# A change to a kernel

A Trainium2 kernel in Tile for eight cores. Each change is traced through the code before it is run; then its result is given, and at the end why.

## The inputs

From the reference program:

~~~python
D_MODEL = 1024
BATCH = 1
SEQ = 1024
DEPTH = 1
HEAD_DIM = 64
N_HEADS = D_MODEL // HEAD_DIM
N_FOX_HEADS = N_HEADS // 2
N_SB_HEADS = N_HEADS - N_FOX_HEADS
FOX_WIDTH = N_FOX_HEADS * HEAD_DIM
SB_WIDTH = N_SB_HEADS * HEAD_DIM
MIX_WIDTH = FOX_WIDTH + SB_WIDTH
IN_COLS = 3 * FOX_WIDTH + N_FOX_HEADS + 3 * SB_WIDTH
D_FF = ((8 * D_MODEL // 3 + 127) // 128) * 128
CONV_WIDTH = 3
BLOCK_Q = 128
EPS = 1e-6
kernel_name = "hybrid_fox_stickbreaking_convffn"
_drawn_inputs = setup_float32
def setup_float32(seed: int = 0) -> dict:
    key = jax.random.key(0)
    ks = jax.random.split(key, 13)
    f32 = jnp.float32
    x = jax.random.normal(ks[0], (BATCH, SEQ, D_MODEL), f32)
    attn_norm_g = 1.0 + 0.05 * jax.random.normal(ks[1], (DEPTH, D_MODEL), f32)
    w_in = jax.random.normal(ks[2], (DEPTH, D_MODEL, IN_COLS), f32) * D_MODEL ** -0.5
    forget_bias = (jnp.linspace(1.0, 6.0, N_FOX_HEADS, dtype=f32)[None, :]
                   + 0.1 * jax.random.normal(ks[3], (DEPTH, N_FOX_HEADS), f32))
    fox_out_g = 1.0 + 0.05 * jax.random.normal(ks[4], (DEPTH, FOX_WIDTH), f32)
    sb_out_g = 1.0 + 0.05 * jax.random.normal(ks[5], (DEPTH, SB_WIDTH), f32)
    w_out = jax.random.normal(ks[6], (DEPTH, MIX_WIDTH, D_MODEL), f32) * MIX_WIDTH ** -0.5
    ffn_norm_g = 1.0 + 0.05 * jax.random.normal(ks[7], (DEPTH, D_MODEL), f32)
    w_up = jax.random.normal(ks[8], (DEPTH, D_MODEL, 2 * D_FF), f32) * D_MODEL ** -0.5
    conv_w = jax.random.normal(ks[9], (DEPTH, CONV_WIDTH, 2 * D_FF), f32) * CONV_WIDTH ** -0.5
    conv_b = 0.02 * jax.random.normal(ks[10], (DEPTH, 2 * D_FF), f32)
    w_down = jax.random.normal(ks[11], (DEPTH, D_FF, D_MODEL), f32) * D_FF ** -0.5
    final_norm_g = 1.0 + 0.05 * jax.random.normal(ks[12], (D_MODEL,), f32)
    return {"x": x, "attn_norm_g": attn_norm_g, "w_in": w_in, "forget_bias": forget_bias,
            "fox_out_g": fox_out_g, "sb_out_g": sb_out_g, "w_out": w_out,
            "ffn_norm_g": ffn_norm_g, "w_up": w_up, "conv_w": conv_w, "conv_b": conv_b,
            "w_down": w_down, "final_norm_g": final_norm_g}
def setup_float32(seed=0):
    import zlib
    import numpy as np
    out = dict(_drawn_inputs(seed))
    spreads = {}
    factors = {'conv_b': 5.135}
    for name, (base, spread) in spreads.items():
        noise = np.random.default_rng([zlib.crc32(name.encode()), seed]).standard_normal(out[name].shape)
        drawn = base * np.exp(spread * noise) if base else spread * noise
        out[name] = __import__('jax').numpy.asarray(drawn.astype(out[name].dtype))
    for name, factor in factors.items():
        out[name] = (out[name] * factor).astype(out[name].dtype)
    return out
def setup_inputs():
    return {k: jnp.asarray(v).astype(jnp.bfloat16) for k, v in setup_float32(0).items()}
~~~

## The kernel

This version passes the check below.

~~~python
from contextlib import ExitStack
from concourse import bass, mybir
from concourse.replica_groups import get_cc_xor_peer_info
BF = mybir.dt.bfloat16
F32 = mybir.dt.float32
ALU = mybir.AluOpType
ACT = mybir.ActivationFunctionType
AXX = mybir.AxisListType.X
CORES = ("core_a", "core_b", "hbm")
EPS = 1e-6
NEG = -1.0e30
UPG = ((0, 6), (6, 6), (12, 5), (17, 5))
def input_shard_spec():
    return {"forget_bias": (None, CORES)}
def kernel(tc, ins, outs):
    nc = tc.nc
    out = outs[0]
    x = ins["x"]
    w_in = ins["w_in"]
    w_out = ins["w_out"]
    w_up = ins["w_up"]
    w_down = ins["w_down"]
    pid = nc.partition_id()
    grp = [list(range(8))]
    with (
        tc.sbuf_pool(name="cst", bufs=1) as cst,
        tc.sbuf_pool(name="wts", bufs=1) as wts,
        tc.sbuf_pool(name="wk", bufs=2) as wk,
        ExitStack() as es_at,
        ExitStack() as es_ps2,
    ):
        es_ps = ExitStack()
        ps = es_ps.enter_context(tc.psum_pool(name="ps", bufs=5))
        po = es_ps.enter_context(tc.psum_pool(name="po", bufs=3))
        at = es_at.enter_context(tc.sbuf_pool(name="at", bufs=1))
        es_x = ExitStack()
        es_spp = ExitStack()
        xp = es_x.enter_context(tc.sbuf_pool(name="xp", bufs=1))
        nc.scalar.preload_act_table_set("softplus")
        win = at.tile([128, 8, 386], BF, name="win")
        wf8 = at.tile([128, 8, 8], BF, name="wf8")
        xall = xp.tile([128, 9, 1024], BF, name="xall")
        xs = [xall[:, b + 1, :] for b in range(8)]
        wv = w_in[0].rearrange("(c p) f -> p c f", p=128)
        rows = cst.tile([32, 128], BF, name="rows")
        nc.scalar.dma_start(out=rows[0:8, :], in_=ins["attn_norm_g"][0].rearrange("(c p) -> c p", p=128))
        nc.scalar.dma_start(out=rows[8:16, :], in_=ins["ffn_norm_g"][0].rearrange("(c p) -> c p", p=128))
        nc.scalar.dma_start(out=rows[16:24, 0:64], in_=ins["fox_out_g"][0].rearrange("(c p) -> c p", p=64))
        nc.scalar.dma_start(out=rows[16:24, 64:128], in_=ins["sb_out_g"][0].rearrange("(c p) -> c p", p=64))
        def load_win(i0, i1):
            for i, off in list(enumerate((0, 1544, 512, 2056, 1024, 2568)))[i0:i1]:
                nc.sync.dma_start(out=win[:, :, i * 64:(i + 1) * 64], in_=wv[:, :, bass.ds(pid * 64 + off, 64)])
        for b in range(4):
            nc.sync.dma_start(out=xs[b], in_=x[0, b * 128:(b + 1) * 128, :])
        load_win(0, 6)
        nc.sync.dma_start(out=wf8[:], in_=wv[:, :, 1536:1544])
        for b in range(4, 8):
            nc.sync.dma_start(out=xs[b], in_=x[0, b * 128:(b + 1) * 128, :])
        fb = cst.tile([128, 1], BF, name="fb")
        nc.sync.dma_start(out=fb[:], in_=ins["forget_bias"][0:1, 0:1].to_broadcast([128, 1]))
        crow = cst.tile([44, 4, 128], BF, name="crow")
        for k in range(3):
            nc.sync.dma_start(out=crow[:, k, :], in_=ins["conv_w"][0, k].rearrange("(c p) -> c p", p=128))
        nc.sync.dma_start(out=crow[:, 3, :], in_=ins["conv_b"][0].rearrange("(c p) -> c p", p=128))
        gfin = cst.tile([128, 1024], BF, name="gfin")
        nc.sync.dma_start(out=gfin[:], in_=ins["final_norm_g"].rearrange("(o f) -> o f", o=1).to_broadcast([128, 1024]))
        wo = wts.tile([128, 8, 1024], BF, name="wo")
        nc.sync.dma_start(out=wo[0:64, :, :], in_=w_out[0, 0:512, :].rearrange("(c p) f -> p c f", p=64))
        nc.sync.dma_start(out=wo[64:128, :, :], in_=w_out[0, 512:1024, :].rearrange("(c p) f -> p c f", p=64))
        uv = w_up[0].rearrange("(c p) f -> p c f", p=128)
        wup = []
        for g, (t0, nt) in enumerate(UPG):
            wg = wts.tile([128, 8, 2, nt * 128], BF, name=f"wup{g}")
            wup.append(wg)
        def load_wup(g):
            t0, nt = UPG[g]
            for h in range(2):
                c0 = h * 2816 + t0 * 128
                nc.sync.dma_start(out=wup[g][:, :, h, :], in_=uv[:, :, c0:c0 + nt * 128])
        load_wup(0)
        load_wup(1)
        def tri(name, dt, fill_on, fill_off, base, rowmul, colmul, op=ALU.is_ge):
            t = cst.tile([128, 128], dt, name=name)
            nc.gpsimd.memset(t[:], fill_on)
            nc.gpsimd.affine_select(out=t[:], in_=t[:], pattern=[[colmul, 128]], compare_op=op,
                                    fill=fill_off, base=base, channel_multiplier=rowmul)
            return t
        ident = tri("ident", BF, 1.0, 0.0, 0, 1, -1, ALU.is_equal)
        epsc = cst.tile([128, 1], F32, name="epsc")
        nc.gpsimd.memset(epsc[:], EPS)
        mhalf = cst.tile([128, 8], F32, name="mhalf")
        nc.gpsimd.memset(mhalf[:], -0.5)
        msb = tri("msb", BF, 0.0, NEG, -1, -1, 1)
        mfT = tri("mfT", BF, 0.0, NEG, 0, -1, 1)
        mfq = tri("mfq", BF, 0.0, NEG, 0, 1, -1)
        ntri = tri("ntri", BF, -1.0, 0.0, 0, 1, -1)
        utri = tri("utri", F32, 1.0, 0.0, 0, -1, 1)
        onesf = cst.tile([128, 128], F32, name="onesf")
        nc.gpsimd.memset(onesf[:], 1.0)
        ones = cst.tile([128, 128], BF, name="ones")
        nc.gpsimd.memset(ones[:], 1.0)
        nones = cst.tile([128, 128], BF, name="nones")
        nc.gpsimd.memset(nones[:], -1.0)
        xT = at.tile([128, 8, 1024], BF, name="xT")
        qf = at.tile([97, 1024], BF, name="qf")
        kf = at.tile([97, 1024], BF, name="kf")
        qs = at.tile([128, 1024], BF, name="qs")
        ks = at.tile([128, 1024], BF, name="ks")
        zz = cst.tile([128, 512], BF, name="zz")
        nc.vector.memset(zz[:], 0.0)
        nc.vector.memset(qf[64:97, :], 0.0)
        nc.vector.memset(qf[64:67, :], 1.0)
        nc.vector.memset(kf[64:97, :], 0.0)
        nc.vector.memset(kf[96:97, :], 1.0)
        nc.vector.memset(qs[0:64, :], 0.0)
        nc.vector.memset(ks[0:64, :], 0.0)
        vv = at.tile([128, 8, 130], BF, name="vv")
        nc.vector.memset(vv[:], 1.0)
        oq = at.tile([128, 8, 128], BF, name="oq")
        pt = ps.tile([128, 1024], BF, name="pt", tag="s")
        nc.tensor.transpose(pt[:, 0:24], rows[0:24, :], ident[0:24, 0:24])
        gcol = cst.tile([128, 24], F32, name="gcol")
        nc.vector.tensor_copy(gcol[:], pt[:, 0:24])
        ss = cst.tile([128, 8], F32, name="ss")
        rr = cst.tile([128, 8], F32, name="rr")
        lsp = cst.tile([128, 8], F32, name="lsp")
        lpre = cst.tile([128, 8], F32, name="lpre")
        nc.vector.memset(lpre[:, 0:1], 0.0)
        nfb = cst.tile([128, 1], F32, name="nfb")
        xo = at.tile([128, 1024], BF, name="xo")
        xh = at.tile([128, 1024], BF, name="xh")
        nmx = cst.tile([128, 8, 2], F32, name="nmx")
        def tiles(n):
            return [(c, min(n, c + 4)) for c in range(0, n, 4)]
        def zmat(i, kb, dst, last):
            nc.tensor.matmul(dst, lhsT=ks[:, kb * 128:(kb + 1) * 128], rhs=qs[:, i * 128:(i + 1) * 128],
                             start=True, stop=last and kb < i)
            if kb == i:
                nc.tensor.matmul(dst, lhsT=ident[:], rhs=msb[:], start=False, stop=last)
        sps, sss = {}, {}
        pool_of = {}
        def scale_win(c0, c1, j0=0, j1=8):
            for j in range(j0, j1):
                nc.vector.tensor_scalar(win[:, j, c0:c1], win[:, j, c0:c1], gcol[:, j:j + 1], None, ALU.mult)
        xn = {}
        def norm(b):
            sq = wk.tile([128, 1024], BF, name="sq", bufs=1)
            nc.scalar.activation(sq[:], xs[b], ACT.Square, scale=1.0 / 32, accum_out=ss[:, b:b + 1])
            nc.gpsimd.tensor_tensor(rr[:, b:b + 1], ss[:, b:b + 1], epsc[:], ALU.add)
            nc.gpsimd.tensor_tensor(rr[:, b:b + 1], rr[:, b:b + 1], mhalf[:, 0:1], ALU.pow)
        def scale_x(b):
            xn[b] = xp.tile([128, 1024], BF, name="xn", bufs=3)
            nc.vector.tensor_scalar(xn[b][:], xs[b], rr[:, b:b + 1], None, ALU.mult)
        def xpose(b):
            pt = ps.tile([128, 8, 128], BF, name="pt", tag="s")
            for j in range(8):
                nc.tensor.transpose(pt[:, j, :], xn[b][:, j * 128:(j + 1) * 128], ident[:])
            return pt
        def xpose_out(b, pt, eng):
            dst = xT[:, :, b * 128:(b + 1) * 128]
            if eng is nc.scalar:
                nc.scalar.copy(dst, pt[:])
            else:
                nc.vector.tensor_copy(dst, pt[:])
        def proj_mm(h, t):
            pq = ps.tile([128, 512], F32, name="pq", tag="s")
            for j in range(8):
                nc.tensor.matmul(pq[:], lhsT=win[:, j, t * 128:(t + 1) * 128],
                                 rhs=xT[:, j, 512 * h:512 + 512 * h], start=j == 0, stop=j == 7)
            return pq
        def proj_out(h, t, pq, eng, part):
            cs = slice(512 * h, 512 * h + 512)
            df, ds, mul = (qf, qs, 0.125) if t == 0 else (kf, ks, 1.0)
            dst, src = (ds[64:128, cs], pq[64:128, :]) if part else (df[0:64, cs], pq[0:64, :])
            if eng is nc.scalar:
                nc.scalar.activation(dst, src, ACT.Copy, scale=mul)
            else:
                nc.vector.tensor_scalar(dst, src, mul, None, ALU.mult)
        def proj_v(h):
            for b2 in range(2):
                pv = ps.tile([128, 2, 256], F32, name="pv", tag="s")
                bb = 4 * h + 2 * b2
                for b in range(2):
                    for j in range(8):
                        nc.tensor.matmul(pv[:, b, 0:129], lhsT=xT[:, j, 128 * (bb + b):128 + 128 * (bb + b)],
                                         rhs=win[:, j, 256:385], start=j == 0, stop=j == 7)
                nc.scalar.activation(lsp[:, bb:bb + 2], pv[:, :, 128], ACT.Softplus, bias=nfb[:], scale=-1.0)
                vo = vv[:, bb:bb + 2, :].rearrange("p b (g f) -> p b g f", g=2)[:, :, :, 0:64]
                nc.vector.tensor_copy(vo, pv[:, :, 0:128].rearrange("p b (g f) -> p b g f", g=2))
        def gate_sum():
            for i in range(7):
                nc.vector.tensor_tensor(lpre[:, i + 1:i + 2], lpre[:, i:i + 1], lsp[:, i:i + 1], ALU.add)
            pg = po.tile([128, 512], F32, name="pg", tag="o")
            nc.tensor.matmul(pg[:, 0:8], lhsT=utri[:], rhs=lsp[:], start=True, stop=False)
            nc.tensor.matmul(pg[:, 0:8], lhsT=onesf[:], rhs=lpre[:], start=False, stop=True)
            G = cst.tile([128, 8], F32, name="G")
            nc.vector.tensor_copy(G[:], pg[:, 0:8])
            for t in range(3):
                nc.vector.tensor_copy(stg[:, :, 64 + t], G[:])
                if t < 2:
                    nc.vector.tensor_tensor(G[:], G[:], stg[:, :, 64 + t], ALU.subtract)
        def gate_row(h):
            prow = po.tile([128, 512], F32, name="prow", tag="o")
            for i in range(4):
                nc.tensor.matmul(prow[0:97, i * 128:(i + 1) * 128], lhsT=stg[:, 4 * h + i, :], rhs=ident[:], start=True, stop=True)
            nc.vector.tensor_copy(kf[64:67, 512 * h:512 * h + 512], prow[64:67, :])
        def sb_softplus(i):
            sp = (wts if i < 4 else spp).tile([128, i + 1, 128], BF, name=f"sp{i}")
            for a, e in tiles(i + 1):
                z = ps.tile([128, 4, 128], F32, name="z", tag="s")
                for kb in range(a, e):
                    zmat(i, kb, z[:, kb - a, :], True)
                nc.scalar.activation(sp[:, a:e, :], z[:, 0:e - a, :], ACT.Softplus)
            sps[i] = sp
            if i >= 2:
                sx = (wts if i < 4 else spp).tile([128, i - 1, 128], BF, name=f"sx{i}")
                for kb in range(i - 2, -1, -1):
                    prev = sp[:, i, :] if kb == i - 2 else sx[:, kb + 1, :]
                    nc.gpsimd.tensor_tensor(sx[:, kb, :], prev, sp[:, kb + 1, :], ALU.add)
                sss[i] = sx
        def fox_max(i):
            qsl = slice(i * 128, (i + 1) * 128)
            tl = tiles(i + 1)
            for k, (a, e) in enumerate(tl):
                S = ps.tile([128, 512], F32, name="S", tag="s")
                w = (e - a) * 128
                nc.tensor.matmul(S[:, 0:w], lhsT=qf[0:67, qsl], rhs=kf[0:67, a * 128:e * 128], start=True, stop=e <= i)
                if e > i:
                    nc.tensor.matmul(S[:, w - 128:w], lhsT=ident[:], rhs=mfq[:], start=False, stop=True)
                nc.vector.tensor_reduce(nmx[:, i, k:k + 1], S[:, 0:w], AXX, ALU.max)
            if len(tl) == 2:
                nc.vector.tensor_tensor(nmx[:, i, 0:1], nmx[:, i, 0:1], nmx[:, i, 1:2], ALU.max)
            nc.vector.tensor_scalar(stg[:, i, 96:97], nmx[:, i, 0:1], -1.0, None, ALU.mult)
        def max_row(h):
            pm = po.tile([128, 512], F32, name="pm", tag="o")
            for i in range(4):
                nc.tensor.matmul(pm[0:97, i * 128:(i + 1) * 128], lhsT=stg[:, 4 * h + i, :], rhs=ident[:], start=True, stop=True)
            nc.scalar.copy(qf[96:97, 512 * h:512 * h + 512], pm[96:97, :])
        es_m = ExitStack()
        es_m.enter_context(tc.manual_schedule(engines={mybir.EngineType.PE, mybir.EngineType.Activation, mybir.EngineType.DVE, mybir.EngineType.Pool}))
        warm = po.tile([128, 512], F32, name="warm", tag="o")
        def keep_warm(n):
            for _ in range(n):
                nc.tensor.matmul(warm[:], lhsT=zz[:, 0:128], rhs=zz[:], start=True, stop=True)
        pts = {}
        keep_warm(10)
        norm(0)
        norm(1)
        scale_x(0)
        pts[0] = xpose(0)
        keep_warm(1)
        norm(2)
        scale_x(1)
        pts[1] = xpose(1)
        keep_warm(1)
        xpose_out(0, pts[0], nc.vector)
        norm(3)
        scale_x(2)
        pts[2] = xpose(2)
        keep_warm(1)
        xpose_out(1, pts[1], nc.vector)
        scale_x(3)
        pts[3] = xpose(3)
        keep_warm(3)
        xpose_out(2, pts[2], nc.vector)
        bones = cst.tile([128, 128], BF, name="bones")
        nc.gpsimd.memset(bones[:], 0.0)
        nc.gpsimd.memset(bones[0:64, 0:64], 1.0)
        nc.gpsimd.memset(bones[64:128, 64:128], 1.0)
        nc.gpsimd.memset(xall[96:128, 0, :], 0.0)
        stg = at.tile([128, 8, 97], BF, name="stg")
        nc.gpsimd.memset(stg[:], 0.0)
        send = wts.tile([128, 8, 130], BF, name="send")
        nc.gpsimd.memset(send[:, 0, 0:2], 0.0)
        scale_win(0, 256, 0, 2)
        xpose_out(3, pts[3], nc.vector)
        scale_win(0, 256, 2, 8)
        norm(4)
        norm(5)
        q0 = proj_mm(0, 0)
        k0 = proj_mm(0, 1)
        nc.vector.tensor_copy(win[:, :, 384:385], wf8[:, :, bass.ds(pid, 1)])
        scale_win(256, 385)
        proj_out(0, 0, q0, nc.vector, 0)
        proj_out(0, 0, q0, nc.vector, 1)
        scale_x(4)
        scale_x(5)
        norm(6)
        norm(7)
        nc.gpsimd.tensor_copy(xo[:], xall[:, bass.ds(pid + 1, 1), :])
        nc.gpsimd.tensor_copy(xh[96:128, :], xall[96:128, bass.ds(pid, 1), :])
        proj_out(0, 1, k0, nc.vector, 0)
        proj_out(0, 1, k0, nc.vector, 1)
        scale_x(6)
        scale_x(7)
        nc.vector.tensor_scalar(nfb[:], fb[:], -1.0, None, ALU.mult)
        for b in range(4, 6):
            pts[b] = xpose(b)
            xpose_out(b, pts[b], nc.vector if b % 2 == 0 else nc.scalar)
        proj_v(0)
        for b in range(6, 8):
            pts[b] = xpose(b)
            xpose_out(b, pts[b], nc.vector if b % 2 == 0 else nc.scalar)
        for i in range(4):
            sb_softplus(i)
        proj_v(1)
        q1 = proj_mm(1, 0)
        gate_sum()
        proj_out(1, 0, q1, nc.vector, 0)
        proj_out(1, 0, q1, nc.scalar, 1)
        k1 = proj_mm(1, 1)
        gate_row(0)
        gate_row(1)
        proj_out(1, 1, k1, nc.scalar, 1)
        proj_out(1, 1, k1, nc.vector, 0)
        es_x.close()
        spp = es_spp.enter_context(tc.sbuf_pool(name="spp", bufs=1, reuse_waits="tile"))
        for i in range(4):
            fox_max(i)
        sb_softplus(7)
        sb_softplus(6)
        fox_max(7)
        sb_softplus(5)
        sb_softplus(4)
        nc.scalar.preload_act_table_set("natural_log_exp_and_others")
        def sb_weights(i):
            W = spp.tile([128, 8, 128], BF, name="W", bufs=3)
            for a, e in tiles(i + 1):
                z = ps.tile([128, 4, 128], F32, name="z", tag="s")
                for kb in range(a, e):
                    d = z[:, kb - a, :]
                    zmat(i, kb, d, False)
                    if kb < i:
                        nx = sps[i][:, i, :] if kb == i - 1 else sss[i][:, kb, :]
                        nc.tensor.matmul(d, lhsT=nones[:], rhs=nx, start=False, stop=False)
                    nc.tensor.matmul(d, lhsT=ntri[:], rhs=sps[i][:, kb, :], start=False, stop=True)
                nc.scalar.activation(W[:, a:e, :], z[:, 0:e - a, :], ACT.Exp)
            return W
        def fox_weights(i):
            P = spp.tile([128, 8, 128], BF, name="P", bufs=3)
            for a, e in tiles(i + 1):
                ST = ps.tile([128, 4, 128], F32, name="ST", tag="s")
                for kb in range(a, e):
                    d = ST[:, kb - a, :]
                    nc.tensor.matmul(d, lhsT=kf[:, kb * 128:(kb + 1) * 128], rhs=qf[:, i * 128:(i + 1) * 128],
                                     start=True, stop=kb < i)
                    if kb == i:
                        nc.tensor.matmul(d, lhsT=ident[:], rhs=mfT[:], start=False, stop=True)
                nc.scalar.activation(P[:, a:e, :], ST[:, 0:e - a, :], ACT.Exp)
            return P
        def values(fox, i, wts_):
            O = po.tile([128, 128], F32, name="O", tag="o")
            v0, n = (0, 65) if fox else (65, 64)
            for kb in range(i + 1):
                nc.tensor.matmul(O[:, 0:n], lhsT=wts_[:, kb, :], rhs=vv[:, kb, v0:v0 + n], start=kb == 0, stop=kb == i)
            if fox:
                rc = wk.tile([128, 1], F32, name="rc")
                nc.vector.reciprocal(rc[:], O[:, 64:65])
                nc.vector.tensor_scalar(oq[:, i, 0:64], O[:, 0:64], rc[:], None, ALU.mult)
            else:
                nc.vector.tensor_copy(oq[:, i, 64:128], O[:, 0:64])
        def ship(i):
            pt = ps.tile([128, 128], BF, name="pto", tag="s")
            nc.tensor.transpose(pt[:], oq[:, i, :], ident[:])
            nc.scalar.copy(send[:, i, 2:130], pt[:])
            if i < 7:
                nc.scalar.copy(send[:, i + 1, 0:2], pt[:, 126:128])
        def wo_scale(eng, c):
            eng.tensor_scalar(wo[:, c, :], wo[:, c, :], gcol[:, 16 + c:17 + c], None, ALU.mult)
        def own_x():
            for j0, src, lo in ((2, xo, 0), (0, xh, 96)):
                pt = ps.tile([128, 8, 128], BF, name="pt", tag="s")
                n = 128 - lo
                for j in range(8):
                    nc.tensor.transpose(pt[:, j, 0:n], src[lo:128, j * 128:(j + 1) * 128], ident[lo:128, lo:128])
                w = 128 if lo == 0 else 2
                nc.vector.tensor_copy(xown[:, :, j0:j0 + w], pt[:, :, n - w:n])
        xown = wts.tile([128, 8, 130], BF, name="xown")
        order = ("S6", "W7", "S5", "W6", "M0", "S4", "W5", "C", "W4", "C", "W3", "C", "M1", "C", "G", "P3", "W2", "P7", "P2", "X", "W1",
                 "P6", "W0", "Y", "P5", "P4", "P1", "P0")
        ccol = cst.tile([128, 4, 44], F32, name="ccol")
        def conv_cols():
            pc = ps.tile([128, 1024], BF, name="pc", tag="s")
            for k in range(4):
                nc.tensor.transpose(pc[:, k * 64:k * 64 + 44], crow[:, k, :], ident[0:44, 0:44])
            nc.vector.tensor_copy(ccol[:], pc[:, 0:256].rearrange("p (k f) -> p k f", f=64)[:, :, 0:44])
        pend = []
        shipq = []
        nwo = 4
        def flush(nv, ns):
            while len(shipq) > ns:
                ship(shipq.pop(0))
            while len(pend) > nv:
                p = pend.pop(0)
                values(*p)
                if p[0]:
                    shipq.append(p[1])
        for it in order:
            kind = it[0]
            if kind == "S":
                fox_max(int(it[1]))
            elif kind == "G":
                for c in range(4, 8):
                    wo_scale(nc.gpsimd, c)
            elif kind == "X":
                own_x()
            elif kind == "Y":
                conv_cols()
            elif kind == "M":
                max_row(int(it[1]))
            elif kind == "C":
                nwo -= 1
                wo_scale(nc.vector, nwo)
            else:
                i = int(it[1])
                pend.append((kind == "P", i, sb_weights(i) if kind == "W" else fox_weights(i)))
                flush(2, 1)
        flush(1, 1)
        flush(0, 1)
        keep_warm(1)
        flush(0, 0)
        es_m.close()
        es_spp.close()
        es_at.close()
        es_ps.close()
        ps = es_ps2.enter_context(tc.psum_pool(name="ps2", bufs=6, reuse_waits="tile"))
        po = es_ps2.enter_context(tc.psum_pool(name="po2", bufs=2, reuse_waits="tile"))
        lt = es_at.enter_context(tc.sbuf_pool(name="lt", bufs=1, reuse_waits="tile"))
        wdn = lt.tile([128, 22, 1024], BF, name="wdn")
        oT = wts.tile([128, 8, 130], BF, name="oT")
        with tc.collective(replica_groups=grp, shared_outs=[oT[:]], sems=1) as cc:
            inc = cc.remote_dma_broadcast_einops(oT[:], send[:], remote_sem=cc.sems[0], rearrange="R p S f -> S p R f")
            cc.wait_inc(cc.sems[0], inc, acquire=[oT[:]])
        for g in (2, 3):
            nc.vector.tensor_copy(wup[g][0:1, 0, :, 0:1], oT[0:1, 0, 0:2].unsqueeze(2))
            load_wup(g)
        for j0, j1 in ((0, 6), (6, 12), (12, 17), (17, 22)):
            nc.vector.tensor_copy(wdn[0:1, j0, 0:1], oT[0:1, 0, 0:1])
            nc.sync.dma_start(out=wdn[:, j0:j1, :],
                              in_=w_down[0, j0 * 128:j1 * 128, :].rearrange("(c p) f -> p c f", p=128))
        pxs = []
        for g in range(4):
            px = ps.tile([128, 2, 256], F32, name="px", tag="s")
            nc.tensor.matmul(px[:, :, 0:130], lhsT=ident[:], rhs=xown[:, 2 * g:2 * g + 2, :], start=True, stop=False)
            pxs.append(px)
        warm = po.tile([128, 512], F32, name="warm2", tag="o")
        for _ in range(2):
            nc.tensor.matmul(warm[:], lhsT=zz[:, 0:128], rhs=zz[:], start=True, stop=True)
        sqo = lt.tile([128, 8, 130], BF, name="sqo", tag="ta")
        nc.vector.tensor_tensor(sqo[:, 0:4, :], oT[:, 0:4, :], oT[:, 0:4, :], ALU.mult)
        nc.scalar.activation(sqo[:, 4:8, :], oT[:, 4:8, :], ACT.Square)
        pss = po.tile([128, 512], F32, name="pss", tag="o")
        for c in range(8):
            nc.tensor.matmul(pss[:, 0:130], lhsT=bones[:], rhs=sqo[:, c, :], start=c == 0, stop=c == 7)
        for _ in range(4):
            nc.tensor.matmul(warm[:], lhsT=zz[:, 0:128], rhs=zz[:], start=True, stop=True)
        ro = cst.tile([128, 130], F32, name="ro")
        nc.scalar.activation(ro[:], pss[:, 0:130], ACT.Ln, bias=epsc[:], scale=1.0 / 512)
        nc.scalar.activation(ro[:], ro[:], ACT.Exp, scale=-0.5)
        on = lt.tile([128, 8, 130], BF, name="on", tag="tb")
        for c0, c1, eng in ((0, 2, nc.vector), (6, 8, nc.gpsimd), (2, 4, nc.vector), (4, 6, nc.vector)):
            eng.tensor_tensor(on[:, c0:c1, :], oT[:, c0:c1, :], ro[:].unsqueeze(1).to_broadcast([128, c1 - c0, 130]), ALU.mult)
        x2 = lt.tile([128, 8, 130], F32, name="x2")
        x2g = lt.tile([128, 8, 130], F32, name="x2g")
        x2b = lt.tile([128, 8, 130], BF, name="x2b", tag="tb")
        sq2 = lt.tile([128, 8, 130], BF, name="sq2")
        for g in range(4):
            gs = slice(2 * g, 2 * g + 2)
            px = pxs[g]
            for t in range(2):
                d = 2 * g + t
                for c in range(8):
                    nc.tensor.matmul(px[:, t, 0:130], lhsT=wo[:, c, d * 128:(d + 1) * 128], rhs=on[:, c, :],
                                     start=False, stop=t == 1 and c == 7)
            nc.scalar.activation(sq2[:, gs, :], px[:, :, 0:130], ACT.Square)
            for t in range(2):
                d = 2 * g + t
                nc.vector.tensor_scalar(x2g[:, d, :], px[:, t, 0:130], gcol[:, 8 + d:9 + d], None, ALU.mult)
            if g < 3:
                nc.scalar.copy(x2[:, gs, :], px[:, :, 0:130])
        pss2 = po.tile([128, 512], F32, name="pss2", tag="o")
        for c in range(8):
            nc.tensor.matmul(pss2[:, 0:130], lhsT=ones[:], rhs=sq2[:, c, :], start=c == 0, stop=c == 7)
        r2 = cst.tile([128, 130], F32, name="r2")
        nc.scalar.activation(r2[:], pss2[:, 0:130], ACT.Ln, bias=epsc[:], scale=1.0 / 1024)
        lastx = nc.scalar.activation(r2[:], r2[:], ACT.Exp, scale=-0.5)
        with tc.issue_after(lastx.ins):
            nc.scalar.preload_act_table_set("silu_and_others")
        nc.vector.tensor_copy(x2[:, 6:8, :], pxs[3][:, :, 0:130])
        h2 = lt.tile([128, 8, 130], BF, name="h2", tag="ta")
        for c0, c1, eng in ((0, 2, nc.vector), (6, 8, nc.gpsimd), (2, 4, nc.vector), (4, 6, nc.vector)):
            eng.tensor_tensor(h2[:, c0:c1, :], x2g[:, c0:c1, :], r2[:].unsqueeze(1).to_broadcast([128, c1 - c0, 130]), ALU.mult)
        nc.gpsimd.tensor_copy(x2b[:], x2[:])
        aT = lt.tile([128, 22, 128], BF, name="aT")
        for j in range(22):
            g = 0 if j < 6 else 1 if j < 12 else 2 if j < 17 else 3
            jj = j - UPG[g][0]
            pu = ps.tile([128, 2, 256], F32, name="pu", tag="s")
            us = []
            for t in range(2):
                for c in range(8):
                    nc.tensor.matmul(pu[:, t, 0:130], lhsT=wup[g][:, c, t, jj * 128:(jj + 1) * 128], rhs=h2[:, c, :],
                                     start=c == 0, stop=c == 7)
                ch = t * 22 + j
                u0 = wk.tile([128, 128], F32, name=f"u0{t}", bufs=3)
                nc.scalar.activation(u0[:], pu[:, t, 2:130], ACT.Identity, bias=ccol[:, 3, ch:ch + 1], scale=ccol[:, 2, ch:ch + 1])
                u1 = wk.tile([128, 128], F32, name=f"u1{t}", bufs=3)
                nc.vector.scalar_tensor_tensor(u1[:], pu[:, t, 1:129], ccol[:, 1, ch:ch + 1], u0[:], ALU.mult, ALU.add)
                u2 = wk.tile([128, 128], BF, name=f"u2{t}", bufs=3)
                if t == 1 and j % 3 == 1:
                    v0 = wk.tile([128, 128], F32, name="v0", bufs=2)
                    nc.scalar.activation(v0[:], pu[:, t, 0:128], ACT.Copy, scale=ccol[:, 0, ch:ch + 1])
                    nc.gpsimd.tensor_tensor(u2[:], v0[:], u1[:], ALU.add)
                else:
                    nc.vector.scalar_tensor_tensor(u2[:], pu[:, t, 0:128], ccol[:, 0, ch:ch + 1], u1[:], ALU.mult, ALU.add)
                us.append(u2)
            sg = wk.tile([128, 128], BF, name="sg", bufs=3)
            nc.scalar.activation(sg[:], us[0][:], ACT.Silu)
            nc.gpsimd.tensor_tensor(aT[:, j, :], sg[:], us[1][:], ALU.mult)
        pys = []
        for t in range(2):
            py = ps.tile([128, 512], F32, name="py", tag="s")
            pys.append(py)
            for j in range(22):
                nc.tensor.matmul(py[:], lhsT=aT[:, j, :], rhs=wdn[:, j, t * 512:(t + 1) * 512],
                                 start=j == 0, stop=False)
            for d in range(4):
                nc.tensor.matmul(py[:, d * 128:(d + 1) * 128], lhsT=x2b[:, 4 * t + d, 2:130], rhs=ident[:],
                                 start=False, stop=d == 3)
        fss = cst.tile([128, 2], F32, name="fss")
        fr = cst.tile([128, 1], F32, name="fr")
        for t in range(2):
            sq = wk.tile([128, 1024], BF, name="sq", bufs=1)
            nc.scalar.activation(sq[:, 0:512], pys[t][:], ACT.Square, scale=1.0 / 32, accum_out=fss[:, t:t + 1])
            if t == 0:
                nc.vector.tensor_scalar(fss[:, 0:1], fss[:, 0:1], EPS, None, ALU.add)
        nc.vector.tensor_tensor(fr[:], fss[:, 0:1], fss[:, 1:2], ALU.add)
        nc.gpsimd.tensor_tensor(fr[:], fr[:], mhalf[:, 0:1], ALU.pow)
        yo = lt.tile([128, 1024], BF, name="yo")
        yt = lt.tile([128, 512], BF, name="yt")
        nc.scalar.activation(yt[:], pys[1][:], ACT.Copy, scale=fr[:])
        nc.vector.scalar_tensor_tensor(yo[:, 0:512], pys[0][:], fr[:], gfin[:, 0:512], ALU.mult, ALU.mult)
        nc.vector.tensor_tensor(yo[:, 512:1024], yt[:], gfin[:, 512:1024], ALU.mult)
        flat = wup[0][:].rearrange("p a b f -> p (a b f)")
        every = [flat[:, t * 4096:(t + 1) * 4096].rearrange("p (r f) -> p r f", r=8) for t in range(2)]
        with tc.collective(replica_groups=grp, shared_outs=every, sems=2) as cc:
            for arm in tc.SwitchCoreId([mybir.EngineType.Pool]):
                r = arm.logical % 8
                peer = get_cc_xor_peer_info(arm.logical, r, node_id_4=arm.node_id_4)
                for t in range(2):
                    cc.remote_dma(every[t][:, r, :], yo[:, t * 512:(t + 1) * 512], remote_sem=cc.sems[t], pid=peer.peer_pid,
                                  routing_id=peer.peer_routing_id, dma_engine_mask=peer.peer_dma_mask)
                if r == 0:
                    base = arm.logical - r
                    for t in range(2):
                        tot = sum(bin(get_cc_xor_peer_info(base + k, k, node_id_4=arm.node_id_4).peer_dma_mask).count("1")
                                  for k in range(8))
                        cc.wait_inc(cc.sems[t], tot, acquire=[every[t]])
        ov = out[0].rearrange("(r p) f -> p r f", p=128)
        for t in range(2):
            nc.sync.dma_start(out=ov[:, :, t * 512:(t + 1) * 512], in_=every[t])
~~~

## The check

Each version is built for the chip and then run in the instruction-level simulator with its race detector on. The run must end, and the outputs must be finite and agree with the reference within bounds. A version can fail by a data race, a semaphore race, a deadlock, NaN or inf, wrong values, a read of memory that it has not written, or a refusal by the build. The simulator fills memory that was never written with NaN and refuses most reads of bytes that still belong to an earlier tile. Tile gives a tile its slot at its first write; tiles of one tag take their slots in the order in which the code first writes them, while other ready work may be reordered; a deadlock over slots is found when the kernel is built.

## Change 1, to the kernel above

~~~diff
--- before.py
+++ after.py
@@ -112,8 +112,6 @@
         nc.vector.memset(qf[64:67, :], 1.0)
         nc.vector.memset(kf[64:97, :], 0.0)
         nc.vector.memset(kf[96:97, :], 1.0)
-        nc.vector.memset(qs[0:64, :], 0.0)
-        nc.vector.memset(ks[0:64, :], 0.0)
         vv = at.tile([128, 8, 130], BF, name="vv")
         nc.vector.memset(vv[:], 1.0)
         oq = at.tile([128, 8, 128], BF, name="oq")
@@ -132,11 +130,13 @@
         nmx = cst.tile([128, 8, 2], F32, name="nmx")
         def tiles(n):
             return [(c, min(n, c + 4)) for c in range(0, n, 4)]
-        def zmat(i, kb, dst, last):
-            nc.tensor.matmul(dst, lhsT=ks[:, kb * 128:(kb + 1) * 128], rhs=qs[:, i * 128:(i + 1) * 128],
-                             start=True, stop=last and kb < i)
-            if kb == i:
-                nc.tensor.matmul(dst, lhsT=ident[:], rhs=msb[:], start=False, stop=last)
+        def zmats(i, a, e, z, last):
+            for kb in range(a, e):
+                hp = slice(64 * (kb % 2), 64 * (kb % 2) + 64)
+                nc.tensor.matmul(z[:, kb - a, :], lhsT=ks[hp, kb * 128:(kb + 1) * 128], rhs=qs[hp, i * 128:(i + 1) * 128],
+                                 start=kb == a, stop=last and kb == e - 1 and e <= i)
+            if e > i:
+                nc.tensor.matmul(z[:, i - a, :], lhsT=ident[:], rhs=msb[:], start=False, stop=last)
         sps, sss = {}, {}
         pool_of = {}
         def scale_win(c0, c1, j0=0, j1=8):
@@ -176,6 +176,10 @@
                 nc.scalar.activation(dst, src, ACT.Copy, scale=mul)
             else:
                 nc.vector.tensor_scalar(dst, src, mul, None, ALU.mult)
+        def dup(h, t):
+            ds = qs if t == 0 else ks
+            cs = slice(512 * h, 512 * h + 512)
+            nc.vector.tensor_copy(ds[0:64, cs], ds[64:128, cs])
         def proj_v(h):
             for b2 in range(2):
                 pv = ps.tile([128, 2, 256], F32, name="pv", tag="s")
@@ -208,8 +212,7 @@
             sp = (wts if i < 4 else spp).tile([128, i + 1, 128], BF, name=f"sp{i}")
             for a, e in tiles(i + 1):
                 z = ps.tile([128, 4, 128], F32, name="z", tag="s")
-                for kb in range(a, e):
-                    zmat(i, kb, z[:, kb - a, :], True)
+                zmats(i, a, e, z, True)
                 nc.scalar.activation(sp[:, a:e, :], z[:, 0:e - a, :], ACT.Softplus)
             sps[i] = sp
             if i >= 2:
@@ -283,6 +286,7 @@
         scale_win(256, 385)
         proj_out(0, 0, q0, nc.vector, 0)
         proj_out(0, 0, q0, nc.vector, 1)
+        dup(0, 0)
         scale_x(4)
         scale_x(5)
         norm(6)
@@ -291,6 +295,7 @@
         nc.gpsimd.tensor_copy(xh[96:128, :], xall[96:128, bass.ds(pid, 1), :])
         proj_out(0, 1, k0, nc.vector, 0)
         proj_out(0, 1, k0, nc.vector, 1)
+        dup(0, 1)
         scale_x(6)
         scale_x(7)
         nc.vector.tensor_scalar(nfb[:], fb[:], -1.0, None, ALU.mult)
@@ -313,6 +318,8 @@
         gate_row(1)
         proj_out(1, 1, k1, nc.scalar, 1)
         proj_out(1, 1, k1, nc.vector, 0)
+        dup(1, 0)
+        dup(1, 1)
         es_x.close()
         spp = es_spp.enter_context(tc.sbuf_pool(name="spp", bufs=1, reuse_waits="tile"))
         for i in range(4):
@@ -327,13 +334,13 @@
             W = spp.tile([128, 8, 128], BF, name="W", bufs=3)
             for a, e in tiles(i + 1):
                 z = ps.tile([128, 4, 128], F32, name="z", tag="s")
-                for kb in range(a, e):
-                    d = z[:, kb - a, :]
-                    zmat(i, kb, d, False)
-                    if kb < i:
-                        nx = sps[i][:, i, :] if kb == i - 1 else sss[i][:, kb, :]
-                        nc.tensor.matmul(d, lhsT=nones[:], rhs=nx, start=False, stop=False)
-                    nc.tensor.matmul(d, lhsT=ntri[:], rhs=sps[i][:, kb, :], start=False, stop=True)
+                zmats(i, a, e, z, False)
+                m = min(e, i - 1)
+                if m > a:
+                    nc.tensor.matmul(z[:, 0:m - a, :], lhsT=nones[:], rhs=sss[i][:, a:m, :], start=False, stop=False)
+                if a <= i - 1 < e:
+                    nc.tensor.matmul(z[:, i - 1 - a, :], lhsT=nones[:], rhs=sps[i][:, i, :], start=False, stop=False)
+                nc.tensor.matmul(z[:, 0:e - a, :], lhsT=ntri[:], rhs=sps[i][:, a:e, :], start=False, stop=True)
                 nc.scalar.activation(W[:, a:e, :], z[:, 0:e - a, :], ACT.Exp)
             return W
         def fox_weights(i):
@@ -432,10 +439,10 @@
             inc = cc.remote_dma_broadcast_einops(oT[:], send[:], remote_sem=cc.sems[0], rearrange="R p S f -> S p R f")
             cc.wait_inc(cc.sems[0], inc, acquire=[oT[:]])
         for g in (2, 3):
-            nc.vector.tensor_copy(wup[g][0:1, 0, :, 0:1], oT[0:1, 0, 0:2].unsqueeze(2))
+            nc.gpsimd.tensor_copy(wup[g][0:1, 0, :, 0:1], oT[0:1, 0, 0:2].unsqueeze(2))
             load_wup(g)
         for j0, j1 in ((0, 6), (6, 12), (12, 17), (17, 22)):
-            nc.vector.tensor_copy(wdn[0:1, j0, 0:1], oT[0:1, 0, 0:1])
+            nc.gpsimd.tensor_copy(wdn[0:1, j0, 0:1], oT[0:1, 0, 0:1])
             nc.sync.dma_start(out=wdn[:, j0:j1, :],
                               in_=w_down[0, j0 * 128:j1 * 128, :].rearrange("(c p) f -> p c f", p=128))
         pxs = []
@@ -447,8 +454,8 @@
         for _ in range(2):
             nc.tensor.matmul(warm[:], lhsT=zz[:, 0:128], rhs=zz[:], start=True, stop=True)
         sqo = lt.tile([128, 8, 130], BF, name="sqo", tag="ta")
-        nc.vector.tensor_tensor(sqo[:, 0:4, :], oT[:, 0:4, :], oT[:, 0:4, :], ALU.mult)
-        nc.scalar.activation(sqo[:, 4:8, :], oT[:, 4:8, :], ACT.Square)
+        nc.vector.tensor_tensor(sqo[:, 0:5, :], oT[:, 0:5, :], oT[:, 0:5, :], ALU.mult)
+        nc.scalar.activation(sqo[:, 5:8, :], oT[:, 5:8, :], ACT.Square)
         pss = po.tile([128, 512], F32, name="pss", tag="o")
         for c in range(8):
             nc.tensor.matmul(pss[:, 0:130], lhsT=bones[:], rhs=sqo[:, c, :], start=c == 0, stop=c == 7)
~~~

### Trace

1. Hunks in the diff's order.
 - Memsets of `qs[0:64]` and `ks[0:64]` go.
 - `zmat` becomes `zmats`, with 64-row operands alternating between partitions 0-63 and 64-127 and one start per `z` tile (tag "s", one bank).
 - `dup` is added: a VectorE copy from partitions 64-127 to 0-63.
 - `sb_softplus` calls `zmats`.
 - Four `dup` calls enter the VectorE order.
 - `sb_weights` uses wide `nones` and `ntri` matmuls.
 - Touch writes on `wup[2]`, `wup[3]` and `wdn` move to GpSimd.
 - The `sqo` split moves from 4/4 to 5/3.

2. Removed memsets: are partitions 0-63 of `qs` and `ks` written before each read? `dup(0,0)` and `dup(1,0)` write `qs[0:64, 0:512]` and `qs[0:64, 512:1024]`; `dup(0,1)` and `dup(1,1)` do the same for `ks`. The first four `sb_softplus` calls use only columns 0-511, and both `dup(0,*)` calls precede them. `sb_softplus(7)` needs all columns, and `dup(1,*)` is written before it. The only readers are in `zmats`. Every byte has a writer under its own name.

3. Is `dup` legal and ordered? Input and output are bf16 SBUF, 64 partitions each, starting at 64 and 0. With one tensor input it is not a case of two SBUF inputs in different quadrants; the held-instruction model tracks input and output start quadrants separately, so differing starts only cause a hold. `dup(1,0)` reads what `proj_out(1, 0, q1, nc.scalar, 1)` wrote on ScalarE; Tile emits that semaphore. On VectorE, `dup(1,1)` waits for ScalarE's `proj_out(1, 1, k1, nc.scalar, 1)`, which depends only on `k1` and earlier ScalarE work. None of that waits for `dup(1,*)`, so there is no cycle.

4. Arithmetic of `zmats`. The old product had zeros in rows 0-63, so it equalled the product over rows 64-127. The new one uses rows 0-63 for even kb, which hold a duplicate, and rows 64-127 for odd kb. Each block still gets one 64-row product, not two. For i=0: kb=0, then the mask at `z[:, 0, :]`. For i=7: tile (0,4) has no mask, and tile (4,8) masks `z[:, 3, :]`. The values agree.

5. Written bits: only kb==a carries `start=True`. `z` is 4*128*4 = 2048 bytes, one bank. The start clears the bits of the whole bank on all four quadrants, since M=128. The next block has start False and finds clear bits, so it overwrites; the mask then adds. The Trainium skill's PSUM page describes exactly this idiom: first-flag only on the first matmul issued in the bank, with disjoint columns for the others. In queue order the sums are correct.

6. Does queue order suffice between those matmuls? Run `sb_softplus(1)`: a=0, e=2. At kb=0, `hp` = 0:64, writing `z[:, 0, :]`. At kb=1, `hp` = 64:128, writing `z[:, 1, :]` in the same bank on the same partitions. The operands have K=64 and start at partitions 0 and 64, so they occupy row tiles 0 and 64 of the array. The TensorE page says that matmuls in distinct row groups run concurrently, with starts about 4 ns apart.

7. What forbids it? The Trainium skill's PSUM page states that different row tiles may not access one PSUM bank at the same time, that software must synchronise them, and that two such writes into one bank and quadrant were measured to raise a collision. Here each write has 128 fp32 columns, far above the four at which the error was seen. Disjoint columns do not help, because the conflict goes by bank and quadrant.

8. Does anything in the code separate them? Between kb=0 and kb=1 the loop issues only the two matmuls; the full-height `ident` matmul comes after the loop. Both are on TensorE, and for two TensorE instructions Tile gives queue order only, with no semaphore; row tiles sharing a PSUM tile are the stated exception to its bank safety. In-order matmul completion does not remove the overlap of their streaming. No `stop` or `start` value inserts a wait. The suspicion stands.

9. How often does it occur? With i=0 only kb=0 exists, so there is no conflict. At i=1 there is one pair. A middle trip, i=5: tile (0,4) has row starts 0,64,0,64 and tile (4,6) has 0,64. At i=7 both four-block tiles alternate. `sb_weights` repeats the pattern. The passing version used 128-row operands for all blocks, so it never put two row tiles in one PSUM tile: `own_x` uses a separate `pt` for its 32-row transposes at 96.

10. Wide matmuls in `sb_weights`, i=7: tile (0,4) has m=4, so `sss[7][:, 0:4, :]`, N=512; tile (4,8) has m=6, so blocks 4-5, then block 6 takes `sps[7][:, 7, :]`. `ntri` covers all four. For i=4, m=3 and block 3 takes `sps[4][:, 4, :]`; tile (4,5) gets neither. For i=1, m=0, so `sss[1]` is not indexed. `sx` has i-1 blocks, so bounds hold. N is at most 512 in one bank.

11. GpSimd touches: the operands are all SBUF, one partition, so legal. They read `oT` after `acquire=[oT[:]]`, and the loads still follow by write-after-write on the touched bytes. The `sqo` halves 0:5 and 5:8 cover eight blocks with no overlap, and neither adds a space demand.

12. Weighing: values, initialisation, bounds and slots close. One fault remains: adjacent unsynchronised writes from row tiles 0 and 64 into the same `z` bank, first in `sb_softplus(1)` and on every later alternating pair. It lies in the fixed TensorE order, so it does not depend on a lucky schedule. The doubt is whether the simulator's detector models row-tile concurrency. The forecast is a data race in the form of a PSUM bank conflict.

Verdict before the run: it fails with a data race (chance of passing: 27 in 100).

### Result

The version failed with a data race.

~~~text
concourse.bass_interp.WorkerRaceCondition: Worker process crashed during simulation: 1 (exit code 1), 2 (exit code 1), 3 (exit code 1), 4 (exit code 1), 5 (exit code 1), 6 (exit code 1), 7 (exit code 1), 8 (exit code 1)
Worker 1 raised bass_rust.PsumBankConflict: PSUM bank conflict (core 0): PE WRITE(z_471) and the earlier PE WRITE(z_471) both use PSUM bank 2, partitions 0-31, and nothing orders them: the earlier instruction is PE instruction #264 and engine PE is only synchronized with PE instructions through #194. PSUM collision: two Tensor Engine matmuls from different row tiles (stationary operands at SBUF partitions 0 and 64, tiling mode 64x128) write the same PSUM bank quadrant (partitions 0-127 and 0-127) without ordering. The PE array runs different row tiles of one tiling mode concurrently; on trn2 t [cut]
Prior Instruction I-472 :  PE Matmult wait:S[DVE_88]>=46 out=[dt.float32@z_471_set:[[512, 128], [1, 128]]] in=[dt.bfloat16@qs_203_set+128:[[1024, 64], [1, 128]], dt.bfloat16@ks_204_set:[[1024, 64], [1, 128]]] start_tensor_calc=True stop_tensor_calc=False tile_size=(64, 128) tile_position=(0, 0) ldweights=False  layer=timed_kernel
Current Instruction I-473 :  PE Matmult out=[dt.float32@z_471_set+128:[[512, 128], [1, 128]]] in=[dt.bfloat16@qs_203_set+65664:[[1024, 64], [1, 128]], dt.bfloat16@ks_204_set+65664:[[1024, 64], [1, 128]]] start_tensor_calc=False stop_tensor_calc=False tile_size=(64, 128) tile_position=(64, 0) ldweights=False  layer=timed_kernel
Prior Instruction Traceback:
File "kernel.py", line 310, in kernel
sb_softplus(i)
File "kernel.py", line 215, in sb_softplus
zmats(i, a, e, z, True)
File "kernel.py", line 136, in zmats
nc.tensor.matmul(z[:, kb - a, :], lhsT=ks[hp, kb * 128:(kb + 1) * 128], rhs=qs[hp, i * 128:(i + 1) * 128],
C
~~~

## Trying a fix

Steps 6 to 8 found this fault. Prior I-472 and current I-473 are the kb=0 and kb=1 products of `sb_softplus(1)`, at tile_position (0, 0) and (64, 0), both in z_471, bank 2. Each `z` tile needs one row tile throughout; `sb_weights` shares the cure through `zmats`.

~~~diff
--- before.py
+++ after.py
@@ -133,5 +133,5 @@
         def zmats(i, a, e, z, last):
             for kb in range(a, e):
-                hp = slice(64 * (kb % 2), 64 * (kb % 2) + 64)
+                hp = slice(64 * ((i + a // 4) % 2), 64 * ((i + a // 4) % 2) + 64)
                 nc.tensor.matmul(z[:, kb - a, :], lhsT=ks[hp, kb * 128:(kb + 1) * 128], rhs=qs[hp, i * 128:(i + 1) * 128],
                                  start=kb == a, stop=last and kb == e - 1 and e <= i)
~~~

Within one `z` tile `i` and `a` are fixed, so every 64-row product uses the same row tile; the halves still alternate between consecutive tiles, which lie in different banks. Both halves hold equal data written before use, and no space or count changes. The remaining risk is a 64-row product at partition 64 followed by a 128-row `ident`, `nones` or `ntri` matmul in that bank: a different tiling mode, probably not a conflict. Values after the single start are otherwise untested. Chance of passing: 84 in 100.

The patched version passed the check.

The pass confirms that one row tile per `z` tile clears the conflict; the patched version was not run on a chip. The patch cures the fault and keeps the 64-row products, but gives up row-tile overlap inside a `z` tile. Another place is separate `z` tiles for even and odd `kb`. "the halves still alternate between consecutive tiles" is false from `sb_softplus(7)` to `sb_softplus(6)`: both use partitions 0-63.

## Why change 1 failed

The deciding rule comes from the Trainium skill's PSUM page: different row tiles of one tiling mode may not write one bank and quadrant unordered, whatever the columns. Before the change, full-height `ks` and `qs` operands kept these products in one row tile. A chip is harmed too: the skill measured such writes to end in error 1004 at four or more fp32 columns. This kernel's chip run: not run.

The trace in hindsight. The forecast of a data race was right. Steps 6 to 8 decided it, and they hold; the message reports the very call predicted. Step 12's open doubt, whether the detector models row-tile concurrency, is settled: it does. The patched version keeps the single start of step 5 and the wide matmuls of step 10, so the check accepts both in that version. No second fault showed.

To carry over. When a change shortens matmul operands to fewer than 128 partitions and varies their start partition, list the row tile of each consecutive matmul into one PSUM bank. Different row tiles of one tiling mode that write the same quadrant there need ordering or separate PSUM tiles, even for disjoint columns.
